# A change to a kernel

A Trainium2 kernel in raw Bass for eight cores. Each change is traced through the code before it is run; then its result is given, and at the end why.

## The reference

~~~python
import jax, jax.numpy as jnp
from jax import lax
import numpy as np
D_MODEL = 1024
BATCH = 4
SEQ = 4096
DEPTH = 1
DEC_BATCH = 16
DEC_SEQ = 16
PAST_LEN = 2048
CHUNK = 64
D_MIX = D_MODEL
D_POOL = D_MIX // 2
D_CONV = D_MIX - D_POOL
POOL_WINDOWS = (2, 4, 8, 16)
N_POOL_GROUPS = len(POOL_WINDOWS)
POOL_GROUP = D_POOL // N_POOL_GROUPS
POOL_STATE = max(POOL_WINDOWS) - 1
N_CONV_HEADS = 8
CONV_WIDTH = 3
CONV_STATE = CONV_WIDTH - 1
D_IN = D_POOL + 3 * D_CONV
N_MEM = 256
N_XHEADS = 4
XHEAD_DIM = D_MODEL // N_XHEADS
D_FF = 4 * D_MODEL
EPS = 1e-6
kernel_name = 'hybrid_pool_conv_stream_encoder_step'
def rmsnorm(x, g):
    x32 = x.astype(jnp.float32)
    y = x32 * lax.rsqrt(jnp.mean(jnp.square(x32), axis=-1, keepdims=True) + EPS)
    return (y * g.astype(jnp.float32)).astype(x.dtype)
def group_rmsnorm(y, g, n_groups):
    b, t, d = y.shape
    y32 = y.astype(jnp.float32).reshape(b, t, n_groups, d // n_groups)
    y32 = y32 * lax.rsqrt(jnp.mean(jnp.square(y32), axis=-1, keepdims=True) + EPS)
    return (y32.reshape(b, t, d) * g.astype(jnp.float32)).astype(y.dtype)
def pool_mix(u_ext, start_pos, w_pool, pool_scale):
    b, l, _ = u_ext.shape
    t = l - POOL_STATE
    u32 = u_ext.astype(jnp.float32)
    cs = jnp.cumsum(jnp.pad(u32, ((0, 0), (1, 0), (0, 0))), axis=1)
    pos = start_pos + jnp.arange(t, dtype=jnp.int32)
    lo = POOL_STATE + 1
    outs = []
    for gi, w in enumerate(POOL_WINDOWS):
        sl = slice(gi * POOL_GROUP, (gi + 1) * POOL_GROUP)
        win_sum = cs[:, lo:lo + t, sl] - cs[:, lo - w:lo - w + t, sl]
        cnt = jnp.minimum(pos + 1, w).astype(jnp.float32)[None, :, None]
        outs.append(win_sum / cnt - u32[:, POOL_STATE:, sl])
    pooled = jnp.stack(outs, axis=2)
    mapped = jnp.einsum('btgc,gcd->btgd', pooled, w_pool.astype(jnp.float32))
    return (mapped.reshape(b, t, D_POOL) * pool_scale.astype(jnp.float32)).astype(u_ext.dtype)
def conv_mix(bg, cg, h, conv_prev, w_conv):
    v = cg * h
    v_ext = jnp.concatenate([conv_prev.astype(v.dtype), v], axis=1)
    t = v.shape[1]
    z = sum(w_conv[k] * v_ext[:, k:k + t] for k in range(CONV_WIDTH))
    return bg * z, v_ext[:, -CONV_STATE:]
def memory_kv(mem, g_mem, w_k, w_v):
    m = rmsnorm(mem, g_mem)
    k = jnp.einsum('bmd,dhe->bmhe', m, w_k)
    v = jnp.einsum('bmd,dhe->bmhe', m, w_v)
    return k, v
def cross_attn(xn, mem_k, mem_v, w_q, w_co):
    q = jnp.einsum('btd,dhe->bthe', xn, w_q)
    s = jnp.einsum('bthe,bmhe->bhtm', q, mem_k).astype(jnp.float32) * (XHEAD_DIM ** -0.5)
    p = jax.nn.softmax(s, axis=-1).astype(mem_v.dtype)
    o = jnp.einsum('bhtm,bmhe->bthe', p, mem_v)
    return jnp.einsum('bthe,hed->btd', o, w_co)
def encoder_layer(x, pool_prev, conv_prev, start_pos, mem_k, mem_v,
                  g_mix_pre, w_in, w_pool, pool_scale, w_conv, g_pool_out, g_conv_out, w_out,
                  g_mix_post, g_x_pre, w_q, w_co, g_x_post, g_ff_pre, w_up, w_down, g_ff_post):
    xn = rmsnorm(x, g_mix_pre)
    proj = xn @ w_in
    u, bg, cg, h = jnp.split(proj, [D_POOL, D_POOL + D_CONV, D_POOL + 2 * D_CONV], axis=-1)
    u_ext = jnp.concatenate([pool_prev.astype(u.dtype), u], axis=1)
    y_pool = pool_mix(u_ext, start_pos, w_pool, pool_scale)
    y_conv, conv_state = conv_mix(bg, cg, h, conv_prev, w_conv)
    merged = jnp.concatenate([group_rmsnorm(y_pool, g_pool_out, N_POOL_GROUPS),
                              group_rmsnorm(y_conv, g_conv_out, N_CONV_HEADS)], axis=-1)
    x = x + rmsnorm(merged @ w_out, g_mix_post)
    x = x + rmsnorm(cross_attn(rmsnorm(x, g_x_pre), mem_k, mem_v, w_q, w_co), g_x_post)
    hid = jnp.square(jax.nn.relu(rmsnorm(x, g_ff_pre) @ w_up))
    x = x + rmsnorm(hid @ w_down, g_ff_post)
    return x, u_ext[:, -POOL_STATE:], conv_state
def setup_inputs(seed: int = 0) -> dict:
    key = jax.random.key(seed)
    ks = iter(jax.random.split(key, 40))
    def nrm(shape, scale):
        return jax.random.normal(next(ks), shape, jnp.float32) * scale
    def gain(shape):
        return 1.0 + nrm(shape, 0.05)
    L = DEPTH
    return {
        'x_prompt': nrm((BATCH, SEQ, D_MODEL), 1.0),
        'x_sample': nrm((DEC_BATCH, DEC_SEQ, D_MODEL), 1.0),
        'state_pool': nrm((L, DEC_BATCH, POOL_STATE, D_POOL), 1.0),
        'state_conv': nrm((L, DEC_BATCH, CONV_STATE, D_CONV), 1.0),
        'cache_mem_k': nrm((L, DEC_BATCH, N_MEM, N_XHEADS, XHEAD_DIM), 1.0),
        'cache_mem_v': nrm((L, DEC_BATCH, N_MEM, N_XHEADS, XHEAD_DIM), 1.0),
        'mem_prompt': nrm((BATCH, N_MEM, D_MODEL), 1.0),
        'g_mix_pre': gain((L, D_MODEL)),
        'w_in': nrm((L, D_MODEL, D_IN), D_MODEL ** -0.5),
        'w_pool': nrm((L, N_POOL_GROUPS, POOL_GROUP, POOL_GROUP), POOL_GROUP ** -0.5),
        'pool_scale': 0.5 + nrm((L, D_POOL), 0.1),
        'w_conv': nrm((L, CONV_WIDTH, D_CONV), CONV_WIDTH ** -0.5),
        'g_pool_out': gain((L, D_POOL)),
        'g_conv_out': gain((L, D_CONV)),
        'w_out': nrm((L, D_MIX, D_MODEL), D_MIX ** -0.5),
        'g_mix_post': gain((L, D_MODEL)),
        'g_mem': gain((L, D_MODEL)),
        'w_k': nrm((L, D_MODEL, N_XHEADS, XHEAD_DIM), D_MODEL ** -0.5),
        'w_v': nrm((L, D_MODEL, N_XHEADS, XHEAD_DIM), D_MODEL ** -0.5),
        'g_x_pre': gain((L, D_MODEL)),
        'w_q': nrm((L, D_MODEL, N_XHEADS, XHEAD_DIM), D_MODEL ** -0.5),
        'w_co': nrm((L, N_XHEADS, XHEAD_DIM, D_MODEL), D_MODEL ** -0.5),
        'g_x_post': gain((L, D_MODEL)),
        'g_ff_pre': gain((L, D_MODEL)),
        'w_up': nrm((L, D_MODEL, D_FF), D_MODEL ** -0.5),
        'w_down': nrm((L, D_FF, D_MODEL), D_FF ** -0.5),
        'g_ff_post': gain((L, D_MODEL)),
    }
def reference(x_prompt, x_sample, state_pool, state_conv, cache_mem_k, cache_mem_v, mem_prompt,
              g_mix_pre, w_in, w_pool, pool_scale, w_conv, g_pool_out, g_conv_out, w_out,
              g_mix_post, g_mem, w_k, w_v, g_x_pre, w_q, w_co, g_x_post,
              g_ff_pre, w_up, w_down, g_ff_post):
    yp, ys = x_prompt, x_sample
    bp = x_prompt.shape[0]
    pool_p, conv_p, mk_p, mv_p, pool_s, conv_s = [], [], [], [], [], []
    for l in range(DEPTH):
        lw = (g_mix_pre[l], w_in[l], w_pool[l], pool_scale[l], w_conv[l], g_pool_out[l],
              g_conv_out[l], w_out[l], g_mix_post[l], g_x_pre[l], w_q[l], w_co[l], g_x_post[l],
              g_ff_pre[l], w_up[l], w_down[l], g_ff_post[l])
        mk, mv = memory_kv(mem_prompt, g_mem[l], w_k[l], w_v[l])
        zero_pool = jnp.zeros((bp, POOL_STATE, D_POOL), yp.dtype)
        zero_conv = jnp.zeros((bp, CONV_STATE, D_CONV), yp.dtype)
        yp, sp, cp = encoder_layer(yp, zero_pool, zero_conv, 0, mk, mv, *lw)
        ys, ss, cs = encoder_layer(ys, state_pool[l], state_conv[l], PAST_LEN,
                                   cache_mem_k[l], cache_mem_v[l], *lw)
        pool_p.append(sp); conv_p.append(cp); mk_p.append(mk); mv_p.append(mv)
        pool_s.append(ss); conv_s.append(cs)
    return (yp, ys, jnp.stack(pool_p), jnp.stack(conv_p), jnp.stack(mk_p), jnp.stack(mv_p),
            jnp.stack(pool_s), jnp.stack(conv_s))
~~~

## The kernel

This version passes the check below. Parts that the changes do not touch are left out, as marked.

~~~python
import numpy as np
import concourse.bass as bass
import concourse.mybir as mybir
from concourse.bass_utils import run_bass_kernel_spmd
F32 = mybir.dt.float32
BF16 = mybir.dt.bfloat16
AF = mybir.ActivationFunctionType
ALU = mybir.AluOpType
_ESZ = {F32: 4, BF16: 2, mybir.dt.int32: 4, mybir.dt.uint8: 1}
def _esz(dt):
    return _ESZ[dt]
def ap_rects(ap):
    t = ap.tensor
    name = t.name
    esz = _esz(ap.dtype)
    a = list(ap.ap)
    off = int(ap.offset)
    space = str(t.space)
    if "DRAM" in space.upper() or "HBM" in space.upper():
        lo = off
        hi = off
        for st, cnt in a:
# ... lines 23 to 52 left out
        lo = c0
        hi = c0
# ... lines 55 to 65 left out
    for lo, hi in rs:
# ... lines 67 to 71 left out
def _ov(r, q):
    return r[0] < q[1] and q[0] < r[1] and r[2] < q[3] and q[2] < r[3]
def _covers(big, small):
    return big[0] <= small[0] and big[1] >= small[1] and big[2] <= small[2] and big[3] >= small[3]
# ... lines 76 to 78 left out
    def __init__(self, eng, fn, is_dma, name):
        self.eng = eng
        self.fn = fn
        self.is_dma = is_dma
        self.deps = {}
        self.needs_signal = False
        self.sigval = None
        self.sem = None
        self.semval = None
        self.name = name
# ... lines 89 to 106 left out
    def __init__(self, rect, writer, readers):
        self.rect = rect
        self.writer = writer
        self.readers = readers
class Prog:
    ENGS = ["pe", "act", "dve", "pool", "sp"]
    def __init__(self, nc, n_dma_sems=None):
        self.nc = nc
        self.ops = {e: [] for e in self.ENGS}
        self.state = {}
        self.n_dma_sems = n_dma_sems or {"sp": 20, "pool": 10, "act": 6}
        self.dma_rr = {e: 0 for e in self.ENGS}
        self.dma_last = {}
    def add(self, eng, fn, reads=(), writes=(), dma=False, name=""):
        op = Op(eng, fn, dma, name)
        op.idx = len(self.ops[eng])
        self.ops[eng].append(op)
        rkey = ("dma", id(op)) if dma else eng
        for ap in reads:
            tn, rects = ap_rects(ap)
            recs = self.state.setdefault(tn, [])
            for rect in rects:
                for rec in recs:
                    if _ov(rec.rect, rect):
                        if rec.writer is not None and rec.writer is not op:
                            op.deps.setdefault(rec.writer, "raw")
                            if op.deps[rec.writer] != "raw":
                                op.deps[rec.writer] = "raw"
                        rec.readers = [q for q in rec.readers if q[0] != rkey or not _covers(rect, q[1])]
                        rec.readers.append((rkey, rect, op))
        for ap in writes:
            tn, rects = ap_rects(ap)
            recs = self.state.setdefault(tn, [])
            for rect in rects:
                keep = []
                for rec in recs:
                    if _ov(rec.rect, rect):
                        if rec.writer is not None and rec.writer is not op:
                            op.deps.setdefault(rec.writer, "war")
                        for _, rr, rd in rec.readers:
                            if rd is not op and _ov(rr, rect):
                                op.deps.setdefault(rd, "war")
                        for piece in _minus(rec.rect, rect):
                            keep.append(Rec(piece, rec.writer, [q for q in rec.readers if _ov(q[1], piece)]))
                        continue
                    keep.append(rec)
                keep.append(Rec(rect, op, []))
                recs[:] = keep
        if dma:
            n = self.n_dma_sems[eng]
            slot = self.dma_rr[eng] % n
            self.dma_rr[eng] += 1
            prev = self.dma_last.get((eng, slot))
            op.sem = (eng, slot)
            op.semval = 16 if prev is None else prev.semval + 16
            if prev is not None:
                op.deps.setdefault(prev, "war")
            self.dma_last[(eng, slot)] = op
        return op
    def emit(self, final_wait_eng="sp"):
# ... lines 167 to 191 left out
        for e in ("pe", "act", "dve", "pool"):
            esem[e] = stack.enter_context(nc.semaphore("s_" + e))
        dsem = {}
        for e, n in self.n_dma_sems.items():
            for s in range(n):
                if (e, s) in self.dma_last:
                    dsem[(e, s)] = stack.enter_context(nc.semaphore("d_%s_%d" % (e, s)))
        def run(e, eng):
            seen = {}
            for op in self.ops[e]:
# ... lines 202 to 218 left out
                if op.is_dma:
                    ins.then_inc(dsem[op.sem], 16)
                elif op.needs_signal:
                    ins.then_inc(esem[e], 1)
            if e == final_wait_eng:
# ... lines 224 to 227 left out
        with nc.Block() as block:
            @block.tensor
            def _(eng):
                run("pe", eng)
            @block.scalar
            def _(eng):
                run("act", eng)
            @block.vector
            def _(eng):
                run("dve", eng)
            @block.gpsimd
            def _(eng):
                run("pool", eng)
            @block.sync
            def _(eng):
                run("sp", eng)
        stack.close()
    def stats(self):
        return {e: len(self.ops[e]) for e in self.ENGS}
NCORES = 8
D = 1024
TP = 2048
EPS = 1e-6
RING = 6
XH = 16
NB = 8
XW = 16 + NB * 128 + 32
MW = NB * 128 + 32
UW = 16 + NB * 128 + 64
VW = 2 + NB * 128 + 36
U_TILES = [[(0, 272), (272, 528), (528, 784), (784, 1072)], [(16, 528), (528, 1040)]]
A_TILES = [[(14, 368), (368, 720), (720, 1072)], [(16, 528), (528, 1040)]]
P_TILES = [[(0, 528), (528, 1072)], [(16, 528), (528, 1040)]]
P_AT = [(12, 16), (4, 8)]
MAP_AT = [[[(1, 8), (1, 9), (1, 10), (1, 11)], [(2, 3), (2, 5), (2, 7), (2, 9)], [(2, 11), (3, 0), (3, 2), (3, 4)]],
          [[(1, 4), (1, 5), (1, 6), (1, 7)], [(2, 2), (2, 3), (2, 4), (2, 5)]]]
F_TILES = [[(16, 368), (368, 720), (720, 1072)], [(16, 528), (528, 1040)]]
Q_TILES = [F_TILES[0], [(16, 400), (400, 784), (784, 1040)]]
SMP = "s"
def _blocks():
    out = []
    for g in range(2):
        out += [("w_in", 0, 0), ("w_in", 0, 2), ("w_in", 0, 3), ("w_in", 0, 1), ("w_out", 0, 0), ("w_out", 0, 1)]
        out += [("w_q", 0, 0), ("w_q", 0, 1)]
        if g == 0:
            out += [("w_k", 0, 0), ("w_k", 0, 1), ("w_v", 0, 0), ("w_v", 0, 1)]
            out += [("w_co", 0, 0), ("w_co", 0, 1)]
        else:
            out += [("vw", 0, 0), ("vw", 0, 1)]
        out += [("w_up", 0, c) for c in range(8)]
        out += [("w_down", q, h) for h in range(2) for q in range(4)]
    return out
def build_program():
    nc = bass.Bass("TRN2", target_bir_lowering=False)
    P = Prog(nc, n_dma_sems={"sp": 24, "pool": 12, "act": 2})
    def din(name, shape, dt=F32):
        return nc.dram_tensor(name, list(shape), dt, kind="ExternalInput")
    def dout(name, shape, dt=F32):
        return nc.dram_tensor(name, list(shape), dt, kind="ExternalOutput")
    xp = din("xp", [TP, D]); xh = din("xh", [XH, D]); xsm = din("xsm", [32, D])
    spool = din("spool", [2, 15, 512]); sconv = din("sconv", [2, 2, 512])
    ck = din("ck", [2, 256, D]); cv = din("cv", [2, 256, D]); mem = din("mem", [256, D])
    invc = din("invc", [128, 64]); pvec = din("pvec", [128, 24]); ident = din("ident", [128, 128])
    gnames = ["g_mix_pre", "g_mix_post", "g_x_pre", "g_x_post", "g_ff_pre", "g_ff_post", "g_mem"]
    gd = {n: din(n, [1, D]) for n in gnames}
    gcol = din("gcol", [128, 32])
    wd = {"w_in": din("w_in", [D, 2048]), "w_out": din("w_out", [D, D]), "w_k": din("w_k", [D, D]),
          "w_v": din("w_v", [D, D]), "w_q": din("w_q", [D, D]), "w_co": din("w_co", [D, D]),
# ... lines 296 to 301 left out
    kvsc = nc.dram_tensor("kvsc", [128, 2048], BF16, kind="Internal")
    vwsc = nc.dram_tensor("vwsc", [2, 128, 4096], BF16, kind="Internal")
    def sb(name, shape, dt=F32):
        return nc.alloc_sbuf_tensor(name, list(shape), dt)
    X = sb("X", [128, (NB + 1) * D])
# ... lines 307 to 309 left out
    un = sb("un", [128, 16896])
# ... lines 311 to 313 left out
    idf = sb("idf", [128, 128]); idb = sb("idb", [128, 128], BF16)
    ones = sb("ones", [128, 128], BF16); bd64 = sb("bd64", [128, 128], BF16)
    epsb = sb("epsb", [128, 1])
    gcs = sb("gcs", [128, 32]); pvt = sb("pvt", [128, 24]); psg = sb("psg", [128, 4])
# ... lines 318 to 320 left out
    psel = sb("psel", [128, 544])
    hu = sb("hu", [128, 64]); hv = sb("hv", [128, 8])
    psum = nc.alloc_psum_tensor("psum", [128, 4096], F32)
# ... lines 324 to 328 left out
    def uf(off, n):
        return un[:, off // 4: off // 4 + n]
    def ub(off, n):
        return unb[:, off // 2: off // 2 + n]
    lru = [0] * 8
# ... lines 334 to 336 left out
    def pick(ids):
        i = min(ids, key=lambda k: lru[k])
        lru_n[0] += 1
        lru[i] = lru_n[0]
        return i
    def bank():
        i = pick(bset[0])
        return psum[:, i * 512:(i + 1) * 512]
    def tbank():
        i = pick(tset[0])
        return psum[:, i * 512:(i + 1) * 512], psumb[:, i * 1024:(i + 1) * 1024]
    def pair():
        i = min((0, 2, 4), key=lambda k: max(lru[k], lru[k + 1]))
        lru_n[0] += 1
        lru[i] = lru[i + 1] = lru_n[0]
        return psum[:, i * 512:(i + 2) * 512]
    def mm(out, lhsT, rhs, start, stop):
        P.add("pe", lambda e: e.matmul(out, lhsT=lhsT, rhs=rhs, start=start, stop=stop),
              reads=[lhsT, rhs], writes=[out])
    def tr(out, in_, idn):
        P.add("pe", lambda e: e.transpose(out=out, in_=in_, identity=idn), reads=[in_, idn], writes=[out])
    def act(out, in_, func, scale=1.0, bias=None, accum=None):
        rd = [in_]
# ... lines 360 to 369 left out
        P.add("act", lambda e: e.activation(out=out, in_=in_, func=func, scale=scale, **kw), reads=rd, writes=wr)
    def tt(out, in0, in1, op):
        P.add("dve", lambda e: e.tensor_tensor(out=out, in0=in0, in1=in1, op=op), reads=[in0, in1], writes=[out])
    def ts(out, in0, s1, op0):
        rd = [in0] + ([] if isinstance(s1, float) else [s1])
        P.add("dve", lambda e: e.tensor_scalar(out=out, in0=in0, scalar1=s1, scalar2=None, op0=op0),
              reads=rd, writes=[out])
    def stt(out, in0, scalar, in1, op0, op1):
        rd = [in0, in1] + ([] if isinstance(scalar, float) else [scalar])
        P.add("dve", lambda e: e.scalar_tensor_tensor(out=out, in0=in0, scalar=scalar, in1=in1, op0=op0, op1=op1),
              reads=rd, writes=[out])
    def vcopy(out, in_):
        P.add("dve", lambda e: e.tensor_copy(out=out, in_=in_), reads=[in_], writes=[out])
    def vrecip(out, in_):
        P.add("dve", lambda e: e.reciprocal(out=out, in_=in_), reads=[in_], writes=[out])
    def vnegmax(out, in_):
        P.add("dve", lambda e: e.tensor_reduce(out=out, in_=in_, axis=mybir.AxisListType.X, op=ALU.max, negate=True),
              reads=[in_], writes=[out])
    def vmemset(ap, v):
        P.add("dve", lambda e: e.memset(ap, v), writes=[ap])
    def dma(q, out, in_, rd=True, wr=True):
        P.add(q, lambda e: e.dma_start(out=out, in_=in_), reads=[in_] if rd else [], writes=[out] if wr else [],
              dma=True)
# ... lines 393 to 395 left out
    due = []
    def later(n, fn):
        order[0] += 1
        due.append((now[0] + n + (0 if inside[0] else 1), order[0], fn))
    def tick():
        now[0] += 1
        inside[0] = True
        while True:
            ready = [d for d in due if d[0] <= now[0]]
            if not ready:
                break
            d = min(ready, key=lambda r: r[0:2])
            due.remove(d)
            d[2]()
        inside[0] = False
    def drain():
        while due:
            tick()
    seq = _blocks()
    class Stream:
        def __init__(self):
            self.issued = 0
            self.pos = 0
            self.avail = list(range(RING))
            self.slot_of = {}
            self.held = []
        def view(self, i):
            return ring[self.slot_of[i]][:, :].rearrange("p (kc n) -> p kc n", kc=8)
        def load_first(self):
            wn, r, c = seq[0]
            self.slot_of[0] = self.avail.pop(0)
            dst = self.view(0)
            for k in range(2):
                src = wd[wn][r * 1024 + k * 512:r * 1024 + (k + 1) * 512, c * 512:(c + 1) * 512].rearrange(
                    "(kc p) n -> p kc n", p=128)
                d = dst[:, k * 4:(k + 1) * 4, :]
                P.add("pool", lambda e, src=src, d=d: e.dma_start(out=d, in_=src), reads=[halo] if k == 0 else [],
                      writes=[d], dma=True)
            self.issued = 1
            return dst[:, 0:4, :]
        def load(self, after=None):
            while self.issued < len(seq) and self.avail:
                wn, r, c = seq[self.issued]
                self.slot_of[self.issued] = self.avail.pop(0)
                if wn == "vw":
                    dma("pool", ring[self.slot_of[self.issued]][:, :], vwsc[c])
                    self.issued += 1
                    continue
                src = wd[wn][r * 1024:(r + 1) * 1024, c * 512:(c + 1) * 512].rearrange("(kc p) n -> p kc n", p=128)
                dst = self.view(self.issued)
                P.add("pool", lambda e, src=src, dst=dst: e.dma_start(out=dst, in_=src),
                      reads=[] if after is None else [after], writes=[dst], dma=True)
                self.issued += 1
        def next(self):
            i = self.pos
            self.pos += 1
            self.held.append(i)
            return self.view(i)
        def keep(self, k=0):
            return self.slot_of[self.held.pop(k)]
        def give(self, slot):
            self.avail.append(slot)
            self.load()
        def free(self, k=0):
            i = self.held.pop(k)
            self.avail.append(self.slot_of[i])
            self.load()
    stream = Stream()
    def rows(blk):
        return 32 if blk == SMP else 128
    def xcol(blk):
        return 16 + NB * 128 if blk == SMP else 16 + 128 * blk
    def Xs(blk):
        k = NB if blk == SMP else blk
        return X[0:rows(blk), k * D:(k + 1) * D]
    def stat(k, j, r):
        return st[0:r, k * 8 + j:k * 8 + j + 1]
    def skey(blk):
        return NB if blk == SMP else blk
    def rstd(ss, t, o, n):
        act(t, ss, AF.Ln, scale=1.0 / n, bias=epsb[0:t.shape[0], 0:1])
        act(o, t, AF.Exp, scale=-0.5)
    xs_rr = [0]
    def pre_a(Xap, r, key, on_act=False, xs=None):
        if xs is None:
            k = xs_rr[0] % 2
            xs_rr[0] += 1
            xs = xsb[0:r, k * D:(k + 1) * D]
        act(xs, Xap, AF.Square, accum=stat(key, 3, r))
        rstd(stat(key, 3, r), stat(key, 4, r), stat(key, 5, r), D)
        if on_act:
            act(xs, Xap, AF.Copy, scale=stat(key, 5, r))
        else:
            ts(xs, Xap, stat(key, 5, r), ALU.mult)
        return xs
    def turn_rows(xs, r):
        tb = tbank()[1]
        for c in range(8):
            tr(tb[:, c * 128:c * 128 + r], xs[:, c * 128:(c + 1) * 128], idb[0:r, 0:r])
        return tb
    def pre_b(xs, r, gi, dst3):
        gain_out(turn_rows(xs, r), r, gi, dst3)
    def gain_out(tb, r, gi, dst3):
        src = tb.rearrange("p (c t) -> p c t", c=8)[:, :, 0:r]
        gb = gcs[:, gi * 8:(gi + 1) * 8].unsqueeze(2).to_broadcast([128, 8, r])
        tt(dst3, src, gb, ALU.mult)
    xT3 = xT[:, :].rearrange("p (c t) -> p c t", c=8)
    mg3 = mg[:, 0:8 * MW].rearrange("p (c t) -> p c t", c=8)
    def proj(w, jj, lo, hi):
        out = bank()[:, 0:hi - lo]
        for kc in range(8):
            mm(out, w[:, kc, jj * 128:(jj + 1) * 128], xT3[:, kc, lo:hi], kc == 0, kc == 7)
        return out
    WCO = lambda k, cc: pvt[:, 4 + k * 4 + cc: 5 + k * 4 + cc]
    GCO = lambda cc: pvt[:, 20 + cc:21 + cc]
    def load_gp(n):
        dma("sp", gp[:, :], gd[n][0:1, :].broadcast_to([128, D]), rd=False)
    U_OFF = 0
    V_OFF = 4 * UW * 4
    P_OFF = V_OFF + 4 * VW * 4
    S_OFF = P_OFF + 4 * MW * 2
    SW = [592, 528]
    sA_OFF = S_OFF
    sB_OFF = [sA_OFF + 16 * w for w in SW]
    SQ_OFF = [sB_OFF[g] + 12 * SW[g] for g in range(2)]
    RF_OFF = [o + 3072 for o in SQ_OFF]
    U3 = uf(U_OFF, 4 * UW).rearrange("p (g t) -> p g t", g=4)
    V3 = uf(V_OFF, 4 * VW).rearrange("p (g t) -> p g t", g=4)
    Z3 = uf(U_OFF, 4 * MW).rearrange("p (g t) -> p g t", g=4)
    PL3 = ub(P_OFF, 4 * MW).rearrange("p (g t) -> p g t", g=4)
    US = lambda g, lo, hi: U3[:, g, 16 + NB * 128:UW].rearrange("p (b c) -> p b c", b=2)[:, :, lo:hi]
    VS = lambda g, lo, hi: V3[:, g, 2 + NB * 128:VW].rearrange("p (b c) -> p b c", b=2)[:, :, lo:hi]
    PEND = 16 + NB * 128
    def b2(ap):
        return ap.rearrange("p (b c) -> p b c", b=2)
    def ev_u(g, ps, lo, hi, on_dve):
        h1 = min(hi, PEND)
        if on_dve:
            vcopy(U3[:, g, lo:h1], ps[:, 0:h1 - lo])
        else:
            act(U3[:, g, lo:h1], ps[:, 0:h1 - lo], AF.Copy)
        if hi > PEND:
            act(US(g, 16, 32), b2(ps[:, PEND - lo:hi - lo]), AF.Copy)
    def ev_C(cc, ps, lo, hi):
        l1 = max(lo, 14)
        h1 = min(hi, PEND)
        act(V3[:, cc, l1 - 14:h1 - 14], ps[:, l1 - lo:h1 - lo], AF.Copy)
        if hi > PEND:
            act(VS(cc, 2, 18), b2(ps[:, PEND - lo:hi - lo]), AF.Copy)
    def ev_h(cc, ps, lo, hi):
        l1 = max(lo, 14)
        h1 = min(hi, PEND)
        v = V3[:, cc, l1 - 14:h1 - 14]
        tt(v, ps[:, l1 - lo:h1 - lo], v, ALU.mult)
        if hi > PEND:
            v = VS(cc, 2, 18)
            tt(v, b2(ps[:, PEND - lo:hi - lo]), v, ALU.mult)
    def pool_ops(grp, lo, hi):
        l1 = max(lo, 16)
        h1 = UW if hi > PEND else hi
        W = h1 - l1 + 16
        sA = uf(sA_OFF, 4 * W).rearrange("p (g t) -> p g t", g=4)
        sB = uf(sB_OFF[grp], 3 * W).rearrange("p (g t) -> p g t", g=3)
        u = U3[:, :, l1 - 16:h1]
        p1 = min(hi, PEND)
        n = p1 - l1
        cur = (sA[:, 0, :], sB[:, 0, :], sA[:, 2, :], sB[:, 2, :])
        def fin(g):
            w = 2 << g
            if grp == 0 and lo == 0:
                tt(cur[g][:, 16:32], cur[g][:, 16:32], invcs[:, g * 16:(g + 1) * 16], ALU.mult)
            stt(PL3[:, g, l1 - 16:p1 - 16], cur[g][:, 16:16 + n], 1.0 / w, U3[:, g, l1:p1], ALU.mult, ALU.subtract)
            if hi > PEND:
                cs = b2(cur[g][:, 16 + n:W])[:, :, 16:32]
                stt(b2(PL3[:, g, NB * 128:MW]), cs, 1.0 / w, US(g, 16, 32), ALU.mult, ALU.subtract)
        return [lambda: tt(sA[:, :, 1:W], u[:, :, 1:W], u[:, :, 0:W - 1], ALU.add),
                lambda: fin(0),
                lambda: tt(sB[:, :, 3:W], sA[:, 1:4, 3:W], sA[:, 1:4, 1:W - 2], ALU.add),
                lambda: fin(1),
                lambda: tt(sA[:, 2:4, 7:W], sB[:, 1:3, 7:W], sB[:, 1:3, 3:W - 4], ALU.add),
                lambda: fin(2),
                lambda: tt(sB[:, 2, 15:W], sA[:, 3, 15:W], sA[:, 3, 7:W - 8], ALU.add),
                lambda: fin(3)]
    nrm_rr = [0]
    rf_rr = [0]
    def norm_fin(grp, sq, n, wmat, cnt, src, scal, dst):
        k = nrm_rr[0] % 2
        o2 = tbank()[0][:, 0:n]
# ... lines 584 to 594 left out
    map_rr = [0]
    def sq_slot(grp, n, in_map=False):
        if in_map:
            k = map_rr[0] % 4
            map_rr[0] += 1
            return stgb[:, 512 * k:512 * k + n]
        k = sq_rr[0] % 3
        sq_rr[0] += 1
        return ub(SQ_OFF[grp] + 1024 * k, n)
    def pool_map(grp, g, lo, hi):
        l1 = max(lo, 16) - 16
        h1 = hi - 16
        n = h1 - l1
        out = bank()[:, 0:n]
        mm(out, wpool[:, g * 128:(g + 1) * 128], PL3[:, g, l1:h1], True, True)
        sq = sq_slot(grp, n, True)
        act(sq, out, AF.Square, scale=pvt[:, g:g + 1])
        later(1, lambda: norm_fin(grp, sq, n, ones, 128, out, psg[:, g:g + 1], mg3[:, g, l1:h1]))
    def conv_a(grp, cc):
        act(Z3[:, cc, 0:NB * 128], V3[:, cc, 0:NB * 128], AF.Copy, scale=WCO(0, cc))
        if grp == 0:
            act(b2(Z3[:, cc, NB * 128:MW]), VS(cc, 0, 16), AF.Copy, scale=WCO(0, cc))
    def conv_b(grp, cc, k):
        z = Z3[:, cc, 0:NB * 128]
        stt(z, V3[:, cc, k:k + NB * 128], WCO(k, cc), z, ALU.mult, ALU.add)
        if grp == 0:
            z = b2(Z3[:, cc, NB * 128:MW])
            stt(z, VS(cc, k, k + 16), WCO(k, cc), z, ALU.mult, ALU.add)
    def mix_B(grp, w, cc, lo, hi):
        lo = max(lo, 16)
        n = hi - lo
        ps = proj(w, cc, lo, hi)
        y = Z3[:, cc, lo - 16:hi - 16]
        tt(y, ps, y, ALU.mult)
        sq = sq_slot(grp, n)
        act(sq, y, AF.Square)
        later(2, lambda: norm_fin(grp, sq, n, bd64, 64, y, GCO(cc), mg3[:, 4 + cc, lo - 16:hi - 16]))
    def state_out(grp, src, n, dst):
        ms = stg[0:n, D:D + 512]
        tb = tbank()[0]
        for g in range(4):
            tr(tb[0:n, g * 128:(g + 1) * 128], src(g), idf[:, :])
        vcopy(ms, tb[0:n, :])
        dma("sp", dst, ms, wr=False)
    USs = U3[:, :, 16 + NB * 128:UW].rearrange("p g (b c) -> p g b c", b=2)
    VSs = V3[:, :, 2 + NB * 128:VW].rearrange("p g (b c) -> p g b c", b=2)
    def phase_units(grp, ph):
        nt = len(A_TILES[grp])
        if ph == 0:
            return [(jj, tile) for tile in U_TILES[grp] for jj in range(4)]
        if ph == 1:
            return [(jj, A_TILES[grp][t]) for t in range(nt) for jj in range(4)]
        if ph == 2:
            return [(jj, A_TILES[grp][t]) for jj in range(4) for t in range(nt)]
        if nt == 2:
            return [(jj, A_TILES[grp][t]) for t in range(nt) for jj in range(4)]
        return [(j2 + jj, A_TILES[grp][t]) for j2 in (0, 2) for t in range(nt) for jj in range(2)]
    def stage_A(grp, fill):
        tiles = A_TILES[grp]
# ... lines 654 to 656 left out
        maps = {}
        for tm, at in enumerate(MAP_AT[grp]):
            for g in range(4):
                maps[at[g]] = (g, tm)
        def pool_some(n):
            for _ in range(n):
                if poolq:
                    poolq.pop(0)[1]()
        def conv_some():
            if convq:
                cc, k = convq.pop(0)
                conv_b(grp, cc, k)
                conv_done[cc] += 1
        def conv_start(cc):
            conv_a(grp, cc)
            convq.extend([(cc, 1), (cc, 2)])
        n_all = 0
        for ph in range(4):
            w = stream.next()
            units = phase_units(grp, ph)
            for n, (jj, (lo, hi)) in enumerate(units):
                if n_all in P_AT[grp]:
                    k = P_AT[grp].index(n_all)
                    poolq.extend((P_TILES[grp][k][0], f) for f in pool_ops(grp, *P_TILES[grp][k]))
                if ph == 0:
                    ev_u(jj, proj(w, jj, lo, hi), lo, hi, grp == 0 and n in (5, 7, 9, 11))
                elif ph == 1:
                    ev_C(jj, proj(w, jj, lo, hi), lo, hi)
                elif ph == 2:
                    ev_h(jj, proj(w, jj, lo, hi), lo, hi)
                    if (lo, hi) == tiles[-1]:
                        later(1, lambda jj=jj: conv_start(jj))
                else:
                    while conv_done[jj] < 2:
                        conv_some()
                    mix_B(grp, w, jj, lo, hi)
                if (ph, n) in maps:
                    g, tm = maps[(ph, n)]
                    while any(q[0] < tiles[tm][1] for q in poolq):
                        pool_some(1)
                    pool_map(grp, g, *tiles[tm])
# ... lines 698 to 700 left out
                if grp == 1 or ph == 3 or n % 2 == 1:
                    conv_some()
                if ph == 3 and n == 3:
                    if grp == 0:
                        vt = mgf[:, 4352:4368]
                        vcopy(hv[:, :].rearrange("p (g c) -> p g c", g=4), V3[:, :, NB * 128:NB * 128 + 2])
                        vcopy(vt.rearrange("p (g b c) -> p g b c", g=4, b=2), VSs[:, :, :, 16:18])
                        later(3, lambda vt=vt: state_out(grp, lambda g: vt[:, g * 4:(g + 1) * 4], 4, o_conv_s[:, :]))
                    else:
                        later(3, lambda: state_out(grp, lambda g: V3[:, g, NB * 128:NB * 128 + 2], 2, o_conv_p[:, :]))
                n_all += 1
            if ph == 1:
# ... lines 713 to 715 left out
                if grp == 0:
                    ut = mgf[:, 4224:4352]
                    vcopy(ut.rearrange("p (g b c) -> p g b c", g=4, b=2), USs[:, :, :, 16:32])
                    later(3, lambda ut=ut: state_out(grp, lambda g: ut[:, g * 32:(g + 1) * 32], 32, o_pool_s[:, :]))
                else:
                    later(3, lambda: state_out(grp, lambda g: hu[:, g * 16:(g + 1) * 16], 16, o_pool_p[:, :]))
            stream.free()
        assert not convq and not poolq
    o_rr = [0]
    aq = []
    def weave():
        if aq:
            attn_half(*aq.pop(0))
    def from_mg(blk, kc):
        c0 = xcol(blk) - 16
        return mg3[:, kc, c0:c0 + rows(blk)]
    def from_p(blk, kc):
        if blk == SMP:
            return mgs3[:, kc, :]
        return PT3[blk // 4][:, kc, (blk % 4) * 128:(blk % 4 + 1) * 128]
    def out_block(blk, ws, gi, lhs):
# ... lines 737 to 749 left out
        O = stg[0:r, k * D:(k + 1) * D]
# ... lines 751 to 756 left out
        def p2():
            xs = pre_a(xb, r, key, par)
            later(3, lambda: pre_b(xs, r, gi, xT3[:, :, c0 + 16:c0 + 16 + r]))
# ... lines 760 to 762 left out
    Q_OFF = 0
    PT_OFF = 16896
    PB_OFF = PT_OFF + 16384
    KVP_OFF = PB_OFF + 4096
    KVS_OFF = KVP_OFF + 8192
    MT_OFF = 63488
# ... lines 769 to 776 left out
    KVO = [mgf[:, 0:1024], mgf[:, 1024:2048]]
    mT3 = ub(MT_OFF, 2048).rearrange("p (c t) -> p c t", c=8)
    PT3 = [ub(PT_OFF + 8192 * k, 4096).rearrange("p (c t) -> p c t", c=8) for k in range(2)]
    def q_unit(w, half, jj, lo, hi):
        ps = proj(w, jj, lo, hi)
        act(qT3[:, half * 4 + jj, lo - 16:hi - 16], ps, AF.Copy, scale=0.0625)
# ... lines 783 to 797 left out
        rd = ast[0:r, a0 + 8:a0 + 10]
# ... lines 799 to 811 left out
            def s3():
                vrecip(rd, den)
                for h in range(2):
                    ph = pb[:, h * 256:(h + 1) * 256]
                    ts(ph, ph, rd[:, h:h + 1], ALU.mult)
                def s4():
                    tb = tbank()[1]
                    for c in range(4):
                        tr(tb[:, c * r:(c + 1) * r], pb[:, c * 128:(c + 1) * 128], idb[0:r, 0:r])
                    vcopy(dst, tb[:, 0:4 * r].rearrange("p (c t) -> p c t", c=4))
                    later(1, lambda: attn_done.add((key, hp)))
                later(1 + in_co[0], s4)
            later(1, s3)
        later(1, s2)
    def pv_sample():
        for s in range(2):
            out = bank()[:, 0:128]
            for j in range(8):
                for mc in range(2):
                    mm(out[:, j * 16:(j + 1) * 16], vS_s[s][:, mc * D + j * 128:mc * D + (j + 1) * 128],
                       PTS3[:, (j // 2) * 2 + mc, 16 * s:16 * s + 16], mc == 0, mc == 1)
            vcopy(mgs3[:, :, 16 * s:16 * s + 16], out.rearrange("p (j t) -> p j t", j=8))
    def ck_unit(i):
        b, mc = i // 2, i % 2
        tb = tbank()[1]
        for j in range(8):
            tr(tb[:, j * 128:(j + 1) * 128], ckb[b][:, mc * D + j * 128:mc * D + (j + 1) * 128], idb[:, :])
        vcopy(kT_s[b].rearrange("p (j m) -> p j m", j=8)[:, :, mc * 128:(mc + 1) * 128],
              tb.rearrange("p (j m) -> p j m", j=8))
# ... lines 841 to 857 left out
                def turn(half=half, mc=mc, c=c):
                    tb = tbank()[1]
                    for jj in range(4):
                        tr(tb[:, jj * 128:(jj + 1) * 128], nat[:, c + jj * 128:c + (jj + 1) * 128], idb[:, :])
                    vcopy(dstT[:, half * 4:half * 4 + 4, mc * 128:(mc + 1) * 128],
                          tb[:, 0:512].rearrange("p (j m) -> p j m", j=4))
# ... lines 864 to 890 left out
        for t, (lo, hi) in enumerate(tiles):
# ... lines 892 to 941 left out
    hid3 = ub(0, 32 * MW).rearrange("p (c t) -> p c t", c=32)
    def up_unit(w, c, jj, lo, hi):
        ps = proj(w, jj, lo, hi)
        h = hid3[:, c * 4 + jj, lo - 16:hi - 16]
        act(h, ps, AF.Relu)
        tt(h, h, h, ALU.mult)
# ... lines 948 to 965 left out
    def obuf(blk):
        k = skey(blk)
        return mgf[0:rows(blk), k * 512:(k + 1) * 512]
    def stage_down(grp, hook):
# ... lines 970 to 974 left out
        for h in range(2):
            ws = [stream.next() for _ in range(4)]
            for si, sub in enumerate(subs):
                bks = {b: bank() for b in sub}
                for q in range(4):
                    for b in sub:
                        r = rows(b)
                        c0 = xcol(b) - 16
                        if b == SMP:
                            for kc in range(8):
                                j = kc % 4
                                mm(bks[b][32 * j:32 * j + 32, :], hid3[:, q * 8 + kc, c0:c0 + r], ws[q][:, kc, :],
                                   q == 0 and kc < 4, q == 3 and kc >= 4)
                            if q == 3:
                                act(smx, bks[b], AF.Copy)
                                later(1, lambda h=h: smp_sum(grp, h))
                        else:
                            for kc in range(8):
                                mm(bks[b], hid3[:, q * 8 + kc, c0:c0 + r], ws[q][:, kc, :],
                                   q == 0 and kc == 0, q == 3 and kc == 7)
                            if q == 3:
                                down_evac(grp, h, b, bks[b])
# ... lines 997 to 1001 left out
        bset[0], tset[0] = list(range(6)), [6, 7]
    smx = psel[:, 32:544]
    def smp_sum(grp, h):
        out = bank()[0:32, :]
        mm(out, psel[:, 0:32], smx, True, True)
        down_evac(grp, h, SMP, out)
    def down_evac(grp, h, b, ps):
        r = rows(b)
        key = skey(b)
        if h == 0:
            O = obuf(b)
            act(O, ps, AF.Square, accum=stat(key, 6, r))
            tt(O, ps, gp[0:r, 0:512], ALU.mult)
            return
        k = o_rr[0] % 2
        o_rr[0] += 1
        O = stg[0:r, k * D:k * D + 512]
        act(O, ps, AF.Square, accum=stat(key, 7, r))
        act(stat(key, 0, r), stat(key, 6, r), AF.Identity, bias=stat(key, 7, r))
        rstd(stat(key, 0, r), stat(key, 1, r), stat(key, 2, r), D)
        tt(O, ps, gp[0:r, 512:1024], ALU.mult)
        xb = Xs(b)
        def fin():
            stt(xb[:, 0:512], obuf(b), stat(key, 2, r), xb[:, 0:512], ALU.mult, ALU.add)
            stt(xb[:, 512:1024], O, stat(key, 2, r), xb[:, 512:1024], ALU.mult, ALU.add)
            if b == SMP:
                dma("sp", ysm[:, :], xb, wr=False)
            else:
                r0 = (grp * NB + b) * 128
                dma("sp", yp[r0:r0 + 128, :], xb, wr=False)
        fin()
    def xrow(grp, b):
        r0 = (grp * NB + b) * 128
        return xp[r0:r0 + 128, :]
    halo = stg[0:16, 0:D]
    memx = [uf(PT_OFF + 8192, 1024), uf(PT_OFF + 12288, 1024)]
    xs_pro = [ub(P_OFF + 2048 * i, 1024) for i in range(4)]
    xs_mem = [ub(KVP_OFF + 2048 * i, 1024) for i in range(2)]
    stT = mgf[0:32, 0:512]
    scT = mgf[0:4, 512:1024]
    dma("sp", halo, xh[:, :], rd=False)
    first = stream.load_first()
    dma("sp", Xs(0), xrow(0, 0), rd=False)
    dma("sp", idf[:, :], ident[:, :], rd=False)
    dma("sp", gcs[:, :], gcol[:, :], rd=False)
    dma("sp", Xs(1), xrow(0, 1), rd=False)
    P.add("sp", lambda e: e.dma_start(out=Xs(2), in_=xrow(0, 2)), reads=[first], writes=[Xs(2)], dma=True)
    for b in (3, 4):
        dma("sp", Xs(b), xrow(0, b), rd=False)
    dma("sp", pvt[:, :], pvec[:, :], rd=False)
    dma("sp", invcs[:, :], invc[:, :], rd=False)
    for b in (5, 6, 7):
        dma("sp", Xs(b), xrow(0, b), rd=False)
    dma("sp", Xs(SMP), xsm[:, :], rd=False)
    P.add("pool", lambda e: e.dma_start(out=wpool[:, :].rearrange("p (g d) -> p g d", g=4),
                                        in_=w_pool.rearrange("g c d -> c g d")),
          reads=[Xs(3)], writes=[wpool[:, :]], dma=True)
    stream.load(after=Xs(4))
    vmemset(epsb[:, :], EPS)
    vmemset(ones[:, :], 1.0)
    vmemset(ub(S_OFF, 512), 1.0)
    vmemset(bd64[:, :], 0.0)
    vmemset(bd64[0:64, 0:64], 1.0)
    vmemset(bd64[64:128, 64:128], 1.0)
    vmemset(stT, 0.0)
    for b in range(2):
        dma("sp", stT[b * 16 + 1:b * 16 + 16, :], spool[b], rd=False)
    dma("sp", scT, sconv.rearrange("b r c -> (b r) c"), rd=False)
    vcopy(idb[:, :], idf[:, :])
    tt(psel[:, 0:32], idf[:, 0:32], idf[:, 32:64], ALU.add)
    tt(psel[:, 0:32], psel[:, 0:32], idf[:, 64:96], ALU.add)
    tt(psel[:, 0:32], psel[:, 0:32], idf[:, 96:128], ALU.add)
    pre_q = [(halo, 16, 9, 0, xT3[:, :, 0:16])]
    for b in (0, 1, 2, 3, 4, 5, 6, 7, SMP):
        pre_q.append((Xs(b), rows(b), skey(b), 0, xT3[:, :, xcol(b):xcol(b) + rows(b)]))
    pre_xs = [xs_pro[k % 4][0:q[1], :] for k, q in enumerate(pre_q)]
    pre_tb = {}
    def c_a(k):
        xap, r, key, gi, dst = pre_q[k]
        act(pre_xs[k], xap, AF.Square, accum=stat(key, 3, r))
        rstd(stat(key, 3, r), stat(key, 4, r), stat(key, 5, r), D)
    def c_s(k):
        xap, r, key, gi, dst = pre_q[k]
        ts(pre_xs[k], xap, stat(key, 5, r), ALU.mult)
    def c_t(k):
        pre_tb[k] = turn_rows(pre_xs[k], pre_q[k][1])
    def c_g(k):
        xap, r, key, gi, dst = pre_q[k]
        gain_out(pre_tb.pop(k), r, gi, dst)
    warm = ub(S_OFF, 512)
    def c_w(n):
        out = bank()
        for _ in range(n):
            mm(out, ones[:, :], warm, True, True)
    def chain(text):
        for w in text.split():
            {"A": c_a, "S": c_s, "T": c_t, "G": c_g, "W": c_w}[w[0]](int(w[1:]))
    CHAIN = {0: "A3", 2: "A4", 3: "W8 S3 T3 G3 W8 S4 T4 G4 A5 A6 W4", 4: "A7", 5: "S5 T5 S6 G5 A8", 6: "T6 G6", 7: "S7 A9",
             8: "T7 S8 G7", 9: "T8 G8", 10: "S9", 11: "W3 T9 G9 W2"}
    chain("W11 A0 A1 S0 T0 G0 W2 A2 S1 T1 G1 W7 S2 T2 G2 W5")
    def states_in():
        tb = tbank()[0]
        for g in range(4):
            tr(tb[:, g * 32:(g + 1) * 32], stT[:, g * 128:(g + 1) * 128], idf[0:32, 0:32])
            tr(tb[:, 128 + g * 4:132 + g * 4], scT[:, g * 128:(g + 1) * 128], idf[0:4, 0:4])
        vcopy(USs[:, :, :, 0:16], tb[:, 0:128].rearrange("p (g b c) -> p g b c", g=4, b=2))
        vcopy(VSs[:, :, :, 0:2], tb[:, 128:144].rearrange("p (g b c) -> p g b c", g=4, b=2))
    def fill0(phase, n, total):
        if phase == 0:
            chain(CHAIN.get(n, ""))
            if n == 13:
                states_in()
            elif n == 15:
                tt(psg[:, :], pvt[:, 0:4], pvt[:, 16:20], ALU.mult)
        elif phase == 2 and n == 0:
            load_gp("g_mix_post")
    def fill1(phase, n, total):
        if (phase, n) == (2, 0):
            for b in range(NB):
                dma("sp", Xs(b), xrow(1, b), rd=False)
    mem_xs = [None, None]
    def mem_step(u):
        if u in (1, 3):
            mem_xs[u // 2] = pre_a(memx[u // 2], 128, 10 + u // 2, False, xs_mem[u // 2])
        elif u in (5, 6):
            mc = u - 5
            pre_b(mem_xs[mc], 128, 3, mT3[:, :, mc * 128:(mc + 1) * 128])
    def hook0(h, n):
        if h:
            return
        if n == 0:
            for j in range(2):
                dma("sp", stg[:, j * D:(j + 1) * D], xrow(1, j), rd=False)
        j = n // 4
        if j < NB and n % 4 == 1:
            sl = stg[:, (j % 2) * D:(j % 2 + 1) * D]
            xs = pre_a(sl, 128, 12 + j % 2)
            if j + 2 < NB:
                dma("sp", sl, xrow(1, j + 2), rd=False)
            later(2, lambda: pre_b(xs, 128, 0, xT3[:, :, xcol(j):xcol(j) + 128]))
    def cache_loads():
        for mc in range(2):
            dma("sp", memx[mc], mem[mc * 128:(mc + 1) * 128, :], rd=False)
        for b in range(2):
            P.add("pool", lambda e, b=b: e.dma_start(out=ckb[b].rearrange("p (mc n) -> p mc n", mc=2),
                                                     in_=ck[b].rearrange("(mc p) n -> p mc n", p=128)),
                  writes=[ckb[b]], dma=True)
            P.add("pool", lambda e, b=b: e.dma_start(out=vS_s[b].rearrange("p (mc n) -> p mc n", mc=2),
                                                     in_=cv[b].rearrange("(mc p) n -> p mc n", p=128)),
                  writes=[vS_s[b]], dma=True)
    for grp in range(2):
        if grp == 1:
            for g in range(4):
                vcopy(U3[:, g, 0:16], hu[:, g * 16:(g + 1) * 16])
                vcopy(V3[:, g, 0:2], hv[:, g * 2:(g + 1) * 2])
        stage_A(grp, fill0 if grp == 0 else fill1)
        later(5, cache_loads if grp == 0 else lambda: dma("sp", kT_p, kvsc[:, :]))
        ws = [stream.next(), stream.next()]
        for b in ([0, 1, 2, 3, SMP, 4, 5, 6, 7] if grp == 0 else range(NB)):
# ... lines 1161 to 1174 left out
_CACHE = {}
def _get_program():
    if "nc" not in _CACHE:
        _CACHE["nc"], _CACHE["P"] = build_program()
    return _CACHE["nc"]
def kernel(x_prompt, x_sample, state_pool, state_conv, cache_mem_k, cache_mem_v, mem_prompt,
# ... lines 1181 to 1220 left out
    R = res.results
# ... lines 1222 to 1239 left out
~~~

## The check

Each version is built for the chip and then run in the instruction-level simulator with its race detector on. The run must end, and the outputs must be finite and agree with the reference within bounds. A version can fail by a data race, a semaphore race, a deadlock, NaN or inf, wrong values, a read of memory that it has not written, or a refusal by the build. The simulator fills memory that was never written with NaN and refuses most reads of bytes that still belong to an earlier tile.

## Change 1, to the kernel above

~~~diff
--- before.py
+++ after.py
@@ -257,9 +257,9 @@
 VW = 2 + NB * 128 + 36
 U_TILES = [[(0, 272), (272, 528), (528, 784), (784, 1072)], [(16, 528), (528, 1040)]]
 A_TILES = [[(14, 368), (368, 720), (720, 1072)], [(16, 528), (528, 1040)]]
-P_TILES = [[(0, 528), (528, 1072)], [(16, 528), (528, 1040)]]
-P_AT = [(12, 16), (4, 8)]
-MAP_AT = [[[(1, 8), (1, 9), (1, 10), (1, 11)], [(2, 3), (2, 5), (2, 7), (2, 9)], [(2, 11), (3, 0), (3, 2), (3, 4)]],
+P_TILES = [[(0, 272), (272, 784), (784, 1072)], [(16, 528), (528, 1040)]]
+P_AT = [(4, 12, 16), (4, 8)]
+MAP_AT = [[[(1, 3), (1, 5), (1, 7), (1, 9)], [(1, 11), (2, 1), (2, 3), (2, 5)], [(2, 7), (2, 9), (2, 11), (3, 1)]],
           [[(1, 4), (1, 5), (1, 6), (1, 7)], [(2, 2), (2, 3), (2, 4), (2, 5)]]]
 F_TILES = [[(16, 368), (368, 720), (720, 1072)], [(16, 528), (528, 1040)]]
 Q_TILES = [F_TILES[0], [(16, 400), (400, 784), (784, 1040)]]
@@ -514,7 +514,7 @@
     V_OFF = 4 * UW * 4
     P_OFF = V_OFF + 4 * VW * 4
     S_OFF = P_OFF + 4 * MW * 2
-    SW = [592, 528]
+    SW = [528, 528]
     sA_OFF = S_OFF
     sB_OFF = [sA_OFF + 16 * w for w in SW]
     SQ_OFF = [sB_OFF[g] + 12 * SW[g] for g in range(2)]
@@ -679,7 +679,7 @@
                     k = P_AT[grp].index(n_all)
                     poolq.extend((P_TILES[grp][k][0], f) for f in pool_ops(grp, *P_TILES[grp][k]))
                 if ph == 0:
-                    ev_u(jj, proj(w, jj, lo, hi), lo, hi, grp == 0 and n in (5, 7, 9, 11))
+                    ev_u(jj, proj(w, jj, lo, hi), lo, hi, grp == 0 and 4 <= n < 8)
                 elif ph == 1:
                     ev_C(jj, proj(w, jj, lo, hi), lo, hi)
                 elif ph == 2:
@@ -1035,17 +1035,17 @@
         return xp[r0:r0 + 128, :]
     halo = stg[0:16, 0:D]
     memx = [uf(PT_OFF + 8192, 1024), uf(PT_OFF + 12288, 1024)]
-    xs_pro = [ub(P_OFF + 2048 * i, 1024) for i in range(4)]
+    xs_pro = [ub(V_OFF + 2048 * i, 1024) for i in range(5)]
     xs_mem = [ub(KVP_OFF + 2048 * i, 1024) for i in range(2)]
     stT = mgf[0:32, 0:512]
     scT = mgf[0:4, 512:1024]
     dma("sp", halo, xh[:, :], rd=False)
     first = stream.load_first()
     dma("sp", Xs(0), xrow(0, 0), rd=False)
-    dma("sp", idf[:, :], ident[:, :], rd=False)
-    dma("sp", gcs[:, :], gcol[:, :], rd=False)
+    dma("act", idf[:, :], ident[:, :], rd=False)
+    dma("act", gcs[:, :], gcol[:, :], rd=False)
     dma("sp", Xs(1), xrow(0, 1), rd=False)
-    P.add("sp", lambda e: e.dma_start(out=Xs(2), in_=xrow(0, 2)), reads=[first], writes=[Xs(2)], dma=True)
+    P.add("sp", lambda e: e.dma_start(out=Xs(2), in_=xrow(0, 2)), reads=[Xs(1)], writes=[Xs(2)], dma=True)
     for b in (3, 4):
         dma("sp", Xs(b), xrow(0, b), rd=False)
     dma("sp", pvt[:, :], pvec[:, :], rd=False)
@@ -1068,13 +1068,10 @@
         dma("sp", stT[b * 16 + 1:b * 16 + 16, :], spool[b], rd=False)
     dma("sp", scT, sconv.rearrange("b r c -> (b r) c"), rd=False)
     vcopy(idb[:, :], idf[:, :])
-    tt(psel[:, 0:32], idf[:, 0:32], idf[:, 32:64], ALU.add)
-    tt(psel[:, 0:32], psel[:, 0:32], idf[:, 64:96], ALU.add)
-    tt(psel[:, 0:32], psel[:, 0:32], idf[:, 96:128], ALU.add)
     pre_q = [(halo, 16, 9, 0, xT3[:, :, 0:16])]
     for b in (0, 1, 2, 3, 4, 5, 6, 7, SMP):
         pre_q.append((Xs(b), rows(b), skey(b), 0, xT3[:, :, xcol(b):xcol(b) + rows(b)]))
-    pre_xs = [xs_pro[k % 4][0:q[1], :] for k, q in enumerate(pre_q)]
+    pre_xs = [xs_pro[k % 5][0:q[1], :] for k, q in enumerate(pre_q)]
     pre_tb = {}
     def c_a(k):
         xap, r, key, gi, dst = pre_q[k]
@@ -1096,9 +1093,9 @@
     def chain(text):
         for w in text.split():
             {"A": c_a, "S": c_s, "T": c_t, "G": c_g, "W": c_w}[w[0]](int(w[1:]))
-    CHAIN = {0: "A3", 2: "A4", 3: "W8 S3 T3 G3 W8 S4 T4 G4 A5 A6 W4", 4: "A7", 5: "S5 T5 S6 G5 A8", 6: "T6 G6", 7: "S7 A9",
-             8: "T7 S8 G7", 9: "T8 G8", 10: "S9", 11: "W3 T9 G9 W2"}
-    chain("W11 A0 A1 S0 T0 G0 W2 A2 S1 T1 G1 W7 S2 T2 G2 W5")
+    CHAIN = {0: "A4", 1: "S4 T4 G4", 2: "A5", 3: "A6", 4: "A7", 6: "S5 W2 T5", 7: "S6 W3 G5 T6 W3 G6 A8",
+             8: "S7 T7 A9", 9: "G7 S8", 10: "T8 G8 S9", 11: "W2 T9 G9 W2"}
+    chain("W11 A0 A1 S0 T0 G0 W2 A2 S1 T1 S2 G1 W3 T2 G2 A3 W6 S3 T3 G3")
     def states_in():
         tb = tbank()[0]
         for g in range(4):
@@ -1113,6 +1110,10 @@
                 states_in()
             elif n == 15:
                 tt(psg[:, :], pvt[:, 0:4], pvt[:, 16:20], ALU.mult)
+        elif phase == 3 and n == 11:
+            tt(psel[:, 0:32], idf[:, 0:32], idf[:, 32:64], ALU.add)
+            tt(psel[:, 0:32], psel[:, 0:32], idf[:, 64:96], ALU.add)
+            tt(psel[:, 0:32], psel[:, 0:32], idf[:, 96:128], ALU.add)
         elif phase == 2 and n == 0:
             load_gp("g_mix_post")
     def fill1(phase, n, total):
@@ -1138,7 +1139,9 @@
             xs = pre_a(sl, 128, 12 + j % 2)
             if j + 2 < NB:
                 dma("sp", sl, xrow(1, j + 2), rd=False)
-            later(2, lambda: pre_b(xs, 128, 0, xT3[:, :, xcol(j):xcol(j) + 128]))
+            dst = xT3[:, :, xcol(j):xcol(j) + 128]
+            P.add("sp", lambda e: e.dma_start(out=dst, in_=xs, transpose=True), reads=[xs], writes=[dst], dma=True)
+            later(7, lambda: tt(dst, dst, gcs[:, 0:8].unsqueeze(2).to_broadcast([128, 8, 128]), ALU.mult))
     def cache_loads():
         for mc in range(2):
             dma("sp", memx[mc], mem[mc * 128:(mc + 1) * 128, :], rd=False)
~~~

### Trace

1. Hunks in order.
 - P_TILES, P_AT and MAP_AT for group 0: three pool tiles instead of two, queued at units 4, 12, 16. Maps move earlier.
 - SW[0] goes from 592 to 528, so sB_OFF, SQ_OFF and RF_OFF move down.
 - ev_u in units 4 to 7 evacuates on DVE.
 - xs_pro moves from P_OFF (4 buffers) to V_OFF (5 buffers).
 - The idf and gcs loads move to the act queue. The Xs(2) load names Xs(1) as its read.
 - The three psel adds move to phase 3, n 11.
 - pre_xs goes modulo 5. CHAIN and the prologue text are rewritten.
 - hook0 replaces PE transposes with a DMA transpose into xT and an in-place gain.

2. Pool tile widths. Tile (0,272): l1 = 16, W = 272. Tile (272,784): W = 784-272+16 = 528. Tile (784,1072): h1 = UW = 1104, W = 336. sA takes at most 16*528 bytes and sB 12*528, which is what SW = 528 reserves. SQ_OFF follows, and nothing overlaps.

3. Is U written before each pool tile in program order? U_TILES units are four per tile: columns 0:272 by n = 3, 272:528 by 7, 528:784 by 11, 784:1072 by 15. The queue points 4, 12, 16 come after those units. Tile two reads U from column 256. Tile three also reads the sample states, and `states_in` runs at n 13. Closed by `if n_all in P_AT[grp]`.

4. Maps. The twelve MAP_AT keys are distinct and each n is below 12. At (1,3), n_all = 19, the loop `while any(q[0] < tiles[tm][1] for q in poolq)` with 368 pops the tiles with lo 0 and 272, giving PL3 up to 768, while the map needs 352. The middle map (1,11) uses bound 720; 704 columns are needed and present. The first map of the last tile, (2,7), pops everything. psg is written at phase 0 n 15, before (1,3).
 Z3 lies over U, and `conv_start(0)` comes due after (2,2), n_all 30. Would pool ops still be queued then? There are 24 ops from unit 4. At one per unit they end at 27, where the old 16 from unit 12 also ended. The pop rate is in the left-out lines of stage_A, so this is not fully closed.

5. Prologue order: does each G precede the projection that reads its columns? G0 to G3 are in the prologue, so columns up to 400 are ready. G4 is at n 1; tile 272:528 starts at n 4. G5 and G6 are at n 7 and tile 528:784 starts at 8. G7 is at 9, G8 at 10, G9 at 11, and tile 784:1072 starts at 12. Each A, S, T, G sequence is in order: A9 at 8, S9 at 10, T9 and G9 at 11. The chain holds wherever fill is called within units 1 to 11, except that n 7 must be processed before unit 8 and n 11 before unit 12, which they are.

6. xs_pro reuse. A5 takes buffer 0 after T0, A6 buffer 1 after T1, A7 buffer 2 after T2, A8 buffer 3 after T3, A9 buffer 4 after T4 at n 1. No text is overwritten before its T.
 The region is 10240 bytes of V's 4*1062*4 = 16992. The first V writes are states_in at n 13 and ev_C in phase 1, after T9. The move also frees P_OFF, where PL3 is now written during phase 0. Reads and writes go through P.add, so the waits follow.

7. The warm operand. `warm = ub(S_OFF, 512)` covers 1024 bytes at S_OFF. sA starts at that same S_OFF. The old pool ops began at unit 12, after the last W at 11. Now the first op, `tt(sA[:, :, 1:W], ...)`, can run from unit 4, and W2 at 6, W3 twice at 7 and W2 at 11 then read fp32 pool sums as bf16.
 Is that a race? `mm` passes warm in reads, so the raw dependence on the DVE write and the later war are both recorded. Never-written bytes? Float 0 of sA keeps the memset's ones and floats 1 to 255 are written, so no.
 Values: low halves of fp32 words read as bf16 can hold NaN patterns, so the product in that bank may be non-finite. Who reads it? c_w keeps no handle to `out`. The next user of the bank is proj, with `kc == 0` as start, or another W, with start True, which by the Trainium skill's PSUM page overwrites rather than adds where the matmul writes. No output can inherit the value. It remains a risk if intermediate non-finite PSUM results are themselves rejected.

8. PSUM holding: T1 is followed by S2 then G1, T5 by S6, W3, G5, and T7 by A9, then G7. Each has no second turn_rows before its gain, so the transposed bank is not reused by the chain in between.

9. Load hunks. The act queue has two semaphores, `"act": 2`, and two printed DMAs, so each gets its own slot. idf and gcs are tracked writes before vcopy and G0. Xs(2) reading Xs(1) only adds order. `first` loses its use and nothing else names it.

10. psel. smp_sum in stage_down reads `psel[:, 0:32]`. The adds run in group 0 phase 3, n 11; phase_units gives 2*3*2 = 12 units there, so n 11 exists. smx uses columns 32:544 and is disjoint. The `elif phase == 3` branch hides no other case.

11. The DMA transpose. xs is bf16 [128,1024] in SBUF; dst is [128,8,128] in xT. The DMA page asks for HWDGE, a 2-byte dtype, an SBUF destination, partitions a multiple of 16 and 32-byte alignment. The sp queue is HWDGE and 128 partitions satisfy it. xcol(j) is 16+128j, 32+256j bytes; if xT's row step is XW = 1072, that is 2144 = 67*32 bytes, so every block start stays aligned. The result [p,c,t] = xs[t,128c+p] is what turn_rows gave. The Trainium skill does not say whether the builder takes this three-dimensional form.
 Two transpose streams would corrupt each other, but the printed ones all come from sp. Closure: xs and dst are locals of one hook0 call, so late binding is safe.

12. Timing in hook0. j = 0 comes at n 1, j = 4 at 17, j = 7 at 29. The gain is queued by later(7) and waits on the DMA through its read of dst. xsb is rewritten two steps later, after a war on the DMA's read. The last gain falls near n 36 or into half 1, before the next stage_A, provided the ticks in stage_down's left-out lines continue.

13. Weighing. No printed line gives a race, a stale read or a wrong column. The riskiest new access is W reading sA's bytes; it closes for the outputs because c_w drops `out` and proj starts with `kc == 0`. Next are the builder's acceptance of the transpose form and a possible check on discarded non-finite values. The forecast is a pass, with moderate confidence.

Verdict before the run: it passes the check (chance of passing: 60 in 100).

### Result

The version produced NaN or inf.

~~~text
NonfiniteError: un has 121 nan elements, 0.18463134765625%
~~~

## Trying a fix

Step 7 names the fault. The 121 NaNs are 0.18463134765625% of 65536 elements, and 65536 is 128*512, the size of `warm` in `un`. The operand itself is refused, not the discarded product. A repair can keep `warm` off sA until W2 at n 11.

~~~diff
--- before.py
+++ after.py
@@ -1060,5 +1060,5 @@
     vmemset(epsb[:, :], EPS)
     vmemset(ones[:, :], 1.0)
-    vmemset(ub(S_OFF, 512), 1.0)
+    vmemset(ub(V_OFF + 10240, 512), 1.0)
     vmemset(bd64[:, :], 0.0)
     vmemset(bd64[0:64, 0:64], 1.0)
@@ -1086,5 +1086,5 @@
         xap, r, key, gi, dst = pre_q[k]
         gain_out(pre_tb.pop(k), r, gi, dst)
-    warm = ub(S_OFF, 512)
+    warm = ub(V_OFF + 10240, 512)
     def c_w(n):
         out = bank()
~~~

The ones now fill 1024 bytes behind the five xs_pro buffers, ending at 11264 of V's 16992 bytes. V is first written at n 13, after the last W at n 11, and `vmemset` and `mm` record both accesses. No printed line reads float 0 of sA, so sA does not need the old memset. The chief remaining risk is the DMA transpose's element order, which this failure may have hidden; a pass is somewhat likelier than not. Chance of passing: 68 in 100.

The patched version passed the check.

The run confirms that `warm`'s bytes were the fault: with both hunks the whole change passes in the simulator, the DMA transpose included, though not run on a chip. The patch cures the fault for the check: every W multiplies ones again. It gives up no part of the change and names no extra order. Neither hunk ran alone.

## Why change 1 failed

The check rejects a NaN in an operand that is read, as the message shows, even if the product is discarded. Before the change pool ops were queued no earlier than unit 12, after the last W at 11, so sA could not reach `warm` in time.

A chip's outputs would not be harmed: `c_w` drops `out`, and the Trainium skill's PSUM page says a group's first matmul overwrites. Not run.

On a chip. Only the checker objects to this; by the code and the pages no harm to the result on a chip follows (not run).

The trace in hindsight. Step 7 found the overlap, the early pool op, the later W reads and the NaN patterns, then argued "No output can inherit the value" and left open only a rejection of non-finite PSUM results, where the message names the operand's tensor. The argument is true of the outputs but answers a narrower question than the check asks, which lists "NaN or inf" as a failure. Step 13 then ranked this "possible check on discarded non-finite values" below a pass.

A count was missing too. If the low halves are taken as evenly spread, 128 × 255 of them at 254 NaN patterns in 65536 give about 127 expected NaNs. Once a W follows the first pool op, NaN is practically certain, not a mere possibility. Only the pop rate, in left-out lines, could have delayed that op past unit 11.

Step 7's "W2 at 11" miscounts: the text for unit 11 is "W2 T9 G9 W2", so W2 runs twice there. Step 2's "nothing overlaps" holds for sA, sB and the SQ buffers among themselves; `warm` lies on sA, as step 7 found. Step 12's "xsb is rewritten two steps later" holds only if a step is a block of four units. Step 11's doubt about the transpose form is no second fault: the patched version keeps that form and passes, which says nothing about the chip.

To carry over. When work is moved earlier into scratch that shares bytes with a dummy matmul operand, check the last dummy read against the first new write, and count the NaN patterns if fp32 bytes are then read as bf16. Under a checker that tests operands, a discarded product does not close the question.
